# A change to a kernel

A Trainium2 kernel in raw Bass. Each change is traced through the code before it is run; then its result is given, and at the end why.

## The inputs

From the reference program:

~~~python
D_MODEL = 1024
BATCH = 1
SEQ = 1024
DEPTH = 2
DEC_BATCH = 8
DEC_SEQ = 1
PAST_LEN = 8192
PAGE_SIZE = 128
N_EVEN = (DEPTH + 1) // 2
N_ODD = DEPTH // 2
D_MIX = D_MODEL
D_HALF = D_MIX // 2
H_A = 4
DV_A = D_HALF // H_A
DK_A = DV_A // 2
GLA_RANK = 16
GLA_TAU = 16.0
H_B = 4
DV_B = D_HALF // H_B
DK_B = DV_B // 2
ROPE_BASE = 10000.0
H_C = 4
DK_C = D_HALF // H_C
DV_C = D_HALF // H_C
D_RG = D_HALF
RG_BLOCKS = 8
RG_BW = D_RG // RG_BLOCKS
RG_C = 8.0
CONV_W = 4
D_FF = (8 * D_MODEL + 3 * 256 - 1) // (3 * 256) * 256
CHUNK = 64
EPS = 1e-6
EVEN_SIZES = (H_A * DK_A, H_A * DK_A, H_A * DV_A, D_HALF, GLA_RANK,
              H_B * DK_B, H_B * DK_B, H_B * DV_B, D_HALF)
ODD_SIZES = (H_C * DK_C, H_C * DK_C, H_C * DV_C, H_C, H_C, H_C * DV_C, D_RG, D_RG)
D_IN_EVEN = sum(EVEN_SIZES)
D_IN_ODD = sum(ODD_SIZES)
kernel_name = "hybrid_gla_retnet_mlstm_rglru_step"
~~~

The reference program's inputs, by name, type and shape:

~~~text
x_prompt: float32 [1, 1024, 1024]
x_sample: float32 [8, 1, 1024]
state_gla: float32 [1, 8, 4, 64, 128]
state_ret: float32 [1, 8, 4, 64, 128]
state_mlstm_C: float32 [1, 8, 4, 128, 128]
state_mlstm_n: float32 [1, 8, 4, 128]
state_mlstm_m: float32 [1, 8, 4]
state_rglru_h: float32 [1, 8, 512]
state_rglru_conv: float32 [1, 8, 3, 512]
norm_mix: float32 [2, 1024]
norm_ffn: float32 [2, 1024]
norm_final: float32 [1024]
even_w_in: float32 [1, 1024, 3088]
even_w_lr: float32 [1, 16, 256]
even_b_lr: float32 [1, 256]
even_gn_gla: float32 [1, 512]
even_gn_ret: float32 [1, 512]
even_w_out: float32 [1, 1024, 1024]
odd_w_in: float32 [1, 1024, 3080]
ml_b_i: float32 [1, 4]
ml_b_f: float32 [1, 4]
odd_gn_ml: float32 [1, 512]
rg_conv_w: float32 [1, 4, 512]
rg_conv_b: float32 [1, 512]
rg_w_r: float32 [1, 8, 64, 64]
rg_b_r: float32 [1, 512]
rg_w_i: float32 [1, 8, 64, 64]
rg_b_i: float32 [1, 512]
rg_lam: float32 [1, 512]
odd_w_out: float32 [1, 1024, 1024]
ffn_w_up: float32 [2, 1024, 5632]
ffn_w_down: float32 [2, 2816, 1024]
~~~

## The kernel

This version passes the check below. Parts that the changes do not touch are left out, as marked.

~~~python
from contextlib import ExitStack
import numpy as np
import concourse.bass as bass
from concourse import mybir
F32 = mybir.dt.float32
F32R = mybir.dt.float32r
ALU = mybir.AluOpType
ACT = mybir.ActivationFunctionType
P = 128
D = 1024
KT = D // P
TP = 1024
NS = 8
NT = TP + NS
DFF = 2816
NF = DFF // P
NG = NF // 2
EPS = 1e-6
TAU = 16.0
HD = 128
DK = 64
# ... lines 22 to 25 left out
A, B = 0, 1
W = (512, 520)
C = 128
NC = 4
R0, R1, REF = 31, 95, 63
B_IN, B_OUT, B_FFN = 0, 24, 32
NB = B_FFN + 3 * NF
PC = {}
def _columns():
    at = 0
# ... lines 36 to 39 left out
        at += n
    return at
# ... lines 42 to 55 stand in the diff
                    add(("nrv", N_FFN[L, X]))
                add(("up", L, X, g, q))
                if q % 2:
                    add(("hh", L, X, g, q // 2))
                if q == 2:
                    add(("hl", L, X, g, 0))
                for s in at.get((g, q), ()):
# ... lines 63 to 71 stand in the diff
                        for s in at.get((g, 4), ()):
# ... lines 73 to 103 stand in the diff
            for ph in range(3):
                g, q = places[ph]
                at.setdefault((g + places[3][c], q), []).append((kind, X, c, ph))
        at.setdefault((places[0][0] + places[3][NC], places[0][1]), []).append((kind, X, NC, 0))
        return at
    def out(L, X, n, after):
        for m in range(KT):
            add(("out", L, X, m))
            if m:
                add(("xs", n, m - 1))
            for s in after.get(m, ()):
                add(s)
        add(("xs", n, KT - 1))
    def merge(*ds):
        at = {}
        for d in ds:
            for k, v in d.items():
                at.setdefault(k, []).extend(v)
        return at
    def mix(L, X):
        return [("mx", L, X, h) for h in range(8)]
# ... lines 125 to 166 left out
    at = {}
# ... lines 168 to 199 left out
        at = {}
# ... lines 201 to 207 left out
    def rows(X):
        return {(0, 0): [("r1", X, 0)], (0, 1): [("r1", X, 1)], (0, 2): [("r1", X, 2)], (1, 0): [("p1", X)]}
    projections(A, 4, recurrent(A))
    ffn(0, B, 5, merge(rows(A), scan("s1", A, ((0, 2), (0, 4), (1, 1), (1, 2, 4, 6, 8))),
                       {(9, 0): mix(1, A)[0:2], (9, 1): mix(1, A)[2:4], (9, 2): mix(1, A)[4:6], (9, 3): mix(1, A)[6:8]}))
    out(1, A, 6, {2: [("nrm", 5), ("nrv", 5)]})
# ... lines 214 to 227 stand in the diff
        it = order()
        self.u, self.bank, self.free, self.ev, self.evac = {}, {}, {}, {}, {}
        self.blocks, self.blk = [], {}
        used = [None] * 4
        count = {"D": 0, "A": 0}
        cur = 0
        n_units = 0
        src_first, src_end = [], []
        down = {}
        self.rs_end = {}
        rs_cur = {A: 0, B: 0}
        for x in it:
# ... lines 240 to 254 stand in the diff
            cur += nb
            self.u[x] = u
            self.bank[u] = b
            before = {"D": 0, "A": 0}
            for n in range(b, b + nb):
                if used[n] is not None:
                    e, c = self.ev[used[n]]
# ... lines 262 to 267 stand in the diff
            self.evac[x] = count[e]
            if k in ("sm", "in", "up"):
                rs_cur[X] = count[e]
            new = []
            if k == "sm":
                new = [("sm", x[1])]
            elif k == "in":
                new = [NB * x[1] + x[3]]
            elif k == "out":
                new = [NB * x[1] + B_OUT + x[3]]
# ... lines 278 to 292 stand in the diff
                    at = NB * x[1] + B_FFN + (8 + g * 6 if g < NG - 1 else 4 + (NG - 1) * 6)
                    new = [at, at + 1]
# ... lines 295 to 305 left out
        self.end = src_end
        self.n_units = n_units
        after = {}
# ... lines 309 to 318 left out
        assert sum(1 for x in out if x[0] == "w") == len(self.blocks)
    def done(self, x):
        return self.u[x] + 1
def build(nc, a, o):
    pl = Plan()
    ctx = ExitStack()
    with ctx:
        top = [nc.sbuf_base + (-nc.sbuf_base) % 64]
        def at(name, shape, dt, offset):
            return nc.alloc_sbuf_tensor_at(name, shape, dt, offset=offset, align_bytes=16)
# ... lines 329 to 335 left out
        U = KT * W[B] * 4
        RB = W[B] * 4
        rP, rQ, rSA, rSB = region(2 * U), region(2 * U), region(3 * U), region(3 * U)
        wreg = region(4 * 8192)
        wh = [at(f"wh{s}", [P, D], F32R, wreg + 8192 * s) for s in range(4)]
        wl = [at(f"wl{s}", [P, D], F32R, wreg + 8192 * s + 4096) for s in range(4)]
        wr = [at(f"wr{s}", [P, D], F32, wreg + 8192 * s + 4096) for s in range(4)]
        cc, par = sb("cc", NCC), sb("par", NPC)
        rs = [sb("rsA", W[A]), sb("rsB", W[B])]
# ... lines 345 to 350 left out
        xhA, xlA = at("xh0", [P, KT * W[A]], F32R, rP), at("xl0", [P, KT * W[A]], F32R, rP + U)
        xhB0, xlB0 = at("xh1", [P, KT * W[B]], F32R, rQ), at("xl1", [P, KT * W[B]], F32R, rQ + U)
# ... lines 353 to 358 stand in the diff
        hidh = at("hidh", [P, 4 * W[B]], F32R, rQ)
        hidl = at("hidl", [P, 4 * W[B]], F32R, rQ + 4 * RB)
        hf = at("hf", [P, 4 * W[B]], F32, rQ + 4 * RB)
# ... lines 362 to 364 left out
        for (L, X), b in sbase.items():
# ... lines 366 to 385 left out
        GS = tw("GS", 512, 27136)
# ... lines 387 to 392 left out
        vb = at("vb", [P, 8], F32, mreg + 688)
# ... lines 394 to 429 left out
        ps = ctx.enter_context(nc.psum_tensor("ps", [P, 8, 512], F32))
        def sem(name):
            return ctx.enter_context(nc.semaphore(name))
        s_w = [sem(f"w{s}") for s in range(4)]
        x_in = [sem(f"x_in{m}") for m in range(KT)]
        s_rsw = [sem(f"rsw{n}") for n in range(2)]
        s_prep = [sem(f"prep{X}") for X in (A, B)]
        s_ret = [sem(f"ret{X}") for X in (A, B)]
        s_rgc = [sem(f"rgc{X}") for X in (A, B)]
        (s_const, s_par, s_warm, s_smp, s_smp1, s_odd, s_st0, s_ss0, s_st1, s_ss1, s_rgo, s_y) = (sem(n) for n in (
# ... lines 440 to 445 stand in the diff
            "si", "sr", "hh", "hl", "ga", "mh", "ml", "fin"))
        (s_lf, s_ln, s_lg, s_fx, s_cos, s_rot, s_glr) = (sem(n) for n in ("lf", "ln", "lg", "fx", "cos", "rot", "glr"))
        (s_sc, s_tr, s_kt, s_o, s_kv, s_p, s_m, s_on, s_st, s_var, s_e, s_tok, s_std, s_qk, s_F) = (sem(n) for n in (
            "sc", "tr", "kt", "o", "kv", "p", "m", "on", "st", "var", "e", "tok", "std", "qk", "F"))
        (s_qt, s_pk, s_km, s_kvs, s_sf, s_sn, s_qo, s_q1, s_qm, s_q2, s_qm2, s_q3, s_q4, s_qx) = (sem(n) for n in (
            "qt", "pk", "km", "kvs", "sf", "sn", "qo", "q1", "qm", "q2", "qm2", "q3", "q4", "qx"))
        (s_ra, s_rb, s_rp, s_rc, s_re, s_pt, s_pa, s_pw) = (sem(n) for n in (
            "ra", "rb", "rp", "rc", "re", "pt", "pa", "pw"))
        (s_bc, s_ty, s_kt1, s_in, s_o1, s_ar, s_my, s_pp, s_y1, s_v1, s_d, s_tk1, s_it, s_s1) = (sem(n) for n in (
            "bc", "ty", "kt1", "in", "o1", "ar", "my", "pp", "y1", "v1", "d", "tk1", "it", "s1"))
        (s_xc, s_lam, s_lam2, s_th, s_rat, s_rsq, s_ru) = (sem(n) for n in ("xc", "lam", "lam2", "th", "rat", "rsq", "ru"))
# ... lines 457 to 465 stand in the diff
            return t[:, j * W[X]:(j + 1) * W[X]]
        def cut(ap, X):
            return ap if X == A else ap.rearrange("p (c w) -> p c w", c=2)
        def bank(b, X, first=0, end=P):
# ... lines 470 to 472 left out
        def heads(t, X, first, n, lo, hi, e=slice(0, P)):
# ... lines 474 to 481 left out
        def source_ready(eng, n, m):
            X = NORMS[n][0]
# ... lines 484 to 492 stand in the diff
            return 16 if L == 0 else 36
        def side_by_side(s):
# ... lines 495 to 503 left out
        def _(sp):
# ... lines 505 to 522 left out
            def transfer(name, m=None):
# ... lines 524 to 584 left out
                elif name == "smp1out":
                    sp.wait_ge(s_sn1, NS)
                    sp.dma_start(o["ss_odd"].rearrange("b p n -> p b n"),
# ... lines 588 to 593 stand in the diff
                    sp.wait_ge(s_unit, pl.done(("out", 0, A, KT - 1)))
                sp.wait_ge(s_evd, pl.evac["in", 0, X, j])
# ... lines 596 to 599 left out
            def final(m):
                sp.wait_ge(s_fin, m + 2)
                src = x[A][:].rearrange("p (m t) -> p m t", m=KT)
                sp.dma_start(o["yT"][:, m:m + 2, 0:W[A]], src[:, m:m + 2, :]).then_inc(s_y, 16)
            def final_half(c):
                src = x[B][:].rearrange("p (m t) -> p m t", m=KT)
                for m in range(0, KT, 2):
                    sp.wait_ge(s_fin, KT * (1 + c) + m + 2)
                    sp.dma_start(o["yT"][:, m:m + 2, 512 + 260 * c:772 + 260 * c],
                                 src[:, m:m + 2, 260 * c:260 * c + 260]).then_inc(s_y, 16)
            for k, *v in pl.items:
                if k == "w":
                    weights(v[0])
                elif k == "dma":
# ... lines 614 to 619 stand in the diff
                    final_half(v[0])
            sp.wait_ge(s_st0, 16)
            sp.wait_ge(s_ss0, 16)
            sp.wait_ge(s_st1, 32)
            sp.wait_ge(s_ss1, 48)
# ... lines 625 to 627 left out
        def _(pe):
            started = set()
            def banks_free(u):
                ge(pe, s_evd, pl.free[u]["D"])
                ge(pe, s_eva, pl.free[u]["A"])
            def weights_ready(u):
                for n in pl.blk[u]:
                    pe.wait_ge(s_hi, n + 1)
                    if n < 3:
                        pe.wait_ge(s_lod, n + 1)
                    else:
                        pe.wait_ge(s_lo, n - 2)
# ... lines 640 to 648 stand in the diff
                s, b = pl.blk[u][0] % 4, pl.bank[u]
                sh, sl = src
# ... lines 651 to 685 left out
            def on_x(u, X, n, cols):
                fresh = None
                if n not in started:
                    started.add(n)
                    fresh = lambda k: x_tile_ready(n, k)
                dense(u, X, cols, split_of(n), fresh)
            def on_mix(u, L, X):
# ... lines 693 to 728 stand in the diff
                pe.wait_ge(s_acce, 6)
                pe.matmul(ps[:, 6, 0:260], ones, rs[B][:, 0:260], start=True, stop=False)
# ... lines 731 to 926 left out
            for it in pl.items:
                k, *v = it
                u = pl.u.get(it)
                if it == ("sm", 0, A):
# ... lines 931 to 936 stand in the diff
                    norm_half_first()
                elif k == "nx":
# ... lines 939 to 983 left out
        def _(act):
            def weights_hi(n):
                w = block_cols(n)
                act.wait_ge(s_w[n % 4], 16 * (n // 4 + 1))
                raw, hi = wr[n % 4][:, 0:w], wh[n % 4][:, 0:w]
                if w == KT * 16:
                    raw, hi, _ = side_by_side(n % 4)
                act.activation(hi, raw, ACT.Copy).then_inc(s_hi, 1)
# ... lines 992 to 1002 stand in the diff
                ge(act, s_acc, KT * (n - 1) + m - 1)
                act.activation(sq[m % 2][:, 0:W[X]], src, ACT.Square).then_inc(s_sq, 1)
            def x_first(m):
                act.wait_ge(x_in[m], 16)
                act.activation(tile(xhA, m, A), tile(xraw[A], m, A), ACT.Copy, scale=pcol("gmix0", m)).then_inc(s_xh, 1)
# ... lines 1008 to 1010 left out
            def half_square(c, m):
# ... lines 1012 to 1014 left out
                act.wait_ge(s_evd, pl.evac["dh", c, B, m])
                if c and m > 5:
                    act.wait_ge(s_nrme, 1)
# ... lines 1018 to 1023 stand in the diff
                if c == 0:
                    act.activation(rs[B][:, e], ps[:, 6, 0:260], ACT.Sqrt, bias=pcol("eps"), scale=1.0 / D).then_inc(s_rse, 1)
# ... lines 1026 to 1083 left out
            def mix_hi(L, X, h):
# ... lines 1085 to 1094 left out
                dst, src = tile(mixh[L, X], h, X), tile(vm[L, X], h, X)
                if L == 0 or h < 4:
                    act.activation(dst, src, ACT.Copy, scale=pcol(f"gn{L}", h)).then_inc(s_mh, 1)
                else:
                    act.activation(dst, src, ACT.Copy).then_inc(s_mh, 1)
            def hidden_gate(it, X, q):
                act.wait_ge(s_evd, pl.evac[it])
# ... lines 1102 to 1108 stand in the diff
                if i == 0:
                    act.wait_ge(s_ra, X + 1)
                    act.activation(BB[X][0:4, 0:W[X]], BB[X][0:4, 0:W[X]], ACT.Exp, scale=-1.0)
                    act.drain()
                    act.activation(BB[X][0:4, 0:W[X]], BB[X][0:4, 0:W[X]], ACT.Ln, bias=1.0).then_inc(s_rb, 1)
                elif i == 2 and X == B:
                    act.wait_ge(s_rc, 2)
                    act.activation(rsm[0:4, :], rsm[0:4, :], ACT.Exp).then_inc(s_re, 1)
            def mlstm_columns(X):
                act.wait_ge(s_pt, X + 1)
                src = ps[:, 4, :].rearrange("p (c r) -> p c r", c=NC)
# ... lines 1120 to 1174 left out
            for it in pl.items:
                k, *v = it
                if k == "w":
                    weights_hi(v[0])
                elif k == "x0":
# ... lines 1180 to 1185 stand in the diff
                    norm_half(v[0])
                elif k == "xs":
# ... lines 1188 to 1225 left out
        def _(pool):
            def weights_lo(n):
# ... lines 1228 to 1232 left out
                if w == KT * 16:
                    raw, hi, lo = side_by_side(n % 4)
                pool.tensor_tensor(lo, raw, hi.bitcast(F32), ALU.subtract).then_inc(s_lo, 1)
            def x_squares(n, m):
# ... lines 1237 to 1240 left out
                if m == 0:
                    ge(pool, s_evd, pl.rs_end[n])
# ... lines 1243 to 1248 stand in the diff
                    return
# ... lines 1250 to 1256 stand in the diff
            def rotate(X, q):
                j = (2, 3, 6, 7)[q]
                pool.wait_ge(s_prep[X], 64)
                pool.wait_ge(s_evd, pl.evac["in", 0, X, j])
# ... lines 1261 to 1331 left out
            def rows(X):
                pool.wait_ge(s_ra, X + 1)
                pool.memset(RW[X][:], 0.0)
                pool.tensor_copy(h3(sel[X][0:4, :]), bcast(ident[0:4, 0:4], P))
                pool.memset(vt[X][:].rearrange("p (h n) -> p h n", h=4)[:, :, HD:HD + 1], 1.0)
                pool.drain()
                pool.sem_inc(s_rp, 1)
# ... lines 1339 to 1355 left out
            for k, *v in pl.items:
                if k == "w":
# ... lines 1358 to 1363 stand in the diff
                    rotate(*v)
                elif k == "s0i":
# ... lines 1366 to 1382 left out
        def _(v):
            def by_rs(it, dst, X, scale=None):
                u = pl.u[it]
                v.wait_ge(s_unit, u + 1)
                src = bank(pl.bank[u], X)
                if scale is None:
                    mm = v.tensor_tensor(cut(dst, X), src, cut(rs[X][:], X), ALU.mult)
                else:
                    mm = v.scalar_tensor_tensor(cut(dst, X), src, scale, cut(rs[X][:], X), ALU.mult, ALU.mult)
# ... lines 1392 to 1398 stand in the diff
                if n == 1:
# ... lines 1400 to 1405 stand in the diff
                raw, hi, lo = wr[n][:, 0:w], wh[n][:, 0:w], wl[n][:, 0:w]
                if w == KT * 16:
                    raw, hi, lo = side_by_side(n)
                v.tensor_tensor(lo, raw, hi.bitcast(F32), ALU.subtract).then_inc(s_lod, 1)
# ... lines 1410 to 1562 left out
            def gla_sample_end(i):
# ... lines 1564 to 1572 left out
                else:
# ... lines 1574 to 1578 left out
                    v.tensor_tensor(osb[:], osb[:], ors[:], ALU.mult)
                    v.drain()
# ... lines 1581 to 1588 stand in the diff
                else:
                    v.tensor_tensor(lo, src, hi, ALU.subtract).then_inc(s_ml, 1)
            def accumulate(it, L, X, m):
# ... lines 1592 to 1594 left out
                v.wait_ge(s_unit, u + 1)
                t = cut(tile(x[X], m, X), X)
                v.tensor_tensor(t, bank(pl.bank[u], X), t, ALU.add).then_inc(s_evd, 1)
            def up(it, L, X, g, q, n):
                if q % 2 == 0:
# ... lines 1600 to 1605 stand in the diff
                    v.wait_ge(s_sr, n)
                    v.wait_ge(s_unit, u + 1)
                    t = (2 * (g % 2) + q // 2) * W[X]
                    v.tensor_tensor(cut(hf[:, t:t + W[X]], X), bank(pl.bank[u], X), cut(sq[q // 2][:, 0:W[X]], X),
                                    ALU.mult).then_inc(s_evd, 1)
# ... lines 1611 to 1614 left out
            def rows(X, i):
# ... lines 1616 to 1875 left out
            for it in pl.items:
# ... lines 1877 to 1879 left out
                elif k == "x0":
# ... lines 1881 to 1886 stand in the diff
                    norm_half_first()
# ... lines 1888 to 1966 left out
    half = DK // 2
# ... lines 1968 to 1980 left out
    blocks, small = [], []
    for L in range(2):
# ... lines 1983 to 2000 left out
        up, dn = i["ffn_w_up"][L], i["ffn_w_down"][L]
# ... lines 2002 to 2015 left out
    for L in range(2):
# ... lines 2017 to 2081 left out
    return tuple(np.ascontiguousarray(x) for x in out)
~~~

## The check

Each version is built for the chip and then run in the instruction-level simulator with its race detector on. The run must end, and the outputs must be finite and agree with the reference within bounds. A version can fail by a data race, a semaphore race, a deadlock, NaN or inf, wrong values, a read of memory that it has not written, or a refusal by the build. The simulator fills memory that was never written with NaN and refuses most reads of bytes that still belong to an earlier tile. The race detector takes semaphore waits and drains, with what follows from them, as order. Queue order serves between TensorE's matmuls and transposes, except in the row-tile case below; on another engine it does not order a compute instruction's write after an earlier compute instruction's read, whatever the distance. It also counts as data races, when nothing orders them, two engines on one PSUM bank and 32-partition quadrant, reads included; two matmuls from different row tiles of one tiling mode into one bank and quadrant; and two Pool instructions in which different Q7 cores both read or both write the same 16 partitions, the cores being counted from each operand's start partition. A wait on an engine's compute instruction covers its earlier compute instructions. Most reads of SBUF or PSUM bytes last written under another tensor's name are refused, padding included.

## Change 1, to the kernel above

~~~diff
--- before.py
+++ after.py
@@ -42,14 +42,18 @@
 NPC = _columns()
 CC_ID, CC_ONE, CC_MASK, NCC = 0, 128, 256, 384
 NORMS = ((A, "gmix0"), (B, "gmix0"), (A, "gffn0"), (A, "gmix1"), (B, "gffn0"), (B, "gmix1"), (A, "gffn1"),
-         (A, None), (B, "gffn1"), (B, None))
+         (B, "gffn1"), (A, None), (B, None))
+LAST = 7
 IN1 = (12, 13, 14, 15, 20, 21, 22, 23, 0, 1, 2, 3, 4, 5, 6, 7, 8, 9, 10, 11, 16, 17, 18, 19)
 N_IN = {(0, A): 0, (0, B): 1, (1, A): 3, (1, B): 5}
-N_FFN = {(0, A): 2, (0, B): 4, (1, A): 6, (1, B): 8}
+N_FFN = {(0, A): 2, (0, B): 4, (1, A): 6, (1, B): 7}
+PIECE = (0, 1, 4, 5, 6, 7, 3)
+PSTEP = (0, 0, 1, 1, 2, 2, 3)
+PAIRS = ((0, 2), (4, 6), (6, 8), (3, 4))
 def order():
     it = []
     add = it.append
-    def ffn(L, X, n_next, at, halves=False):
+    def ffn(L, X, n_next, at):
         for g in range(NG):
             for q in range(4):
                 if g == 0 and q == 0 and (L, X) in ((0, A), (1, B)):
@@ -63,9 +67,13 @@
                     add(s)
                 if g == 0 and q == 0 and (L, X) in ((0, A), (1, B)):
                     add(("nrm", N_FFN[L, X]))
+            for s in at.get((g, "end"), ()):
+                add(s)
             if g:
                 for m in range(KT):
                     add(("down", L, X, g - 1, m))
+                    for s in at.get((g, "down", m), ()):
+                        add(s)
                     if m == 1:
                         add(("hl", L, X, g, 1))
                     if m == 3:
@@ -73,31 +81,53 @@
                             add(s)
             else:
                 add(("hl", L, X, g, 1))
-        if halves:
-            for c in range(2):
-                for m in range(KT):
-                    add(("dh", c, X, m))
-                    if m:
-                        add(("xe", c, m - 1))
-                    if c and m == 2:
-                        add(("ne", 0))
-                    if c and m == 4:
-                        add(("nr",))
-                    if c and m == 6:
-                        add(("nx", 4))
-                add(("xe", c, KT - 1))
-            add(("nx", 5))
-            add(("nx", 6))
-            add(("nx", 7))
-            add(("fe", 0))
-            add(("ne", 1))
-            add(("fe", 1))
-            return
         for m in range(KT):
             add(("down", L, X, NG - 1, m))
-            if m:
+            for s in at.get((NG, "down", m), ()):
+                add(s)
+            if m and n_next:
                 add(("xs", n_next, m - 1))
-        add(("xs", n_next, KT - 1))
+        if n_next:
+            add(("xs", n_next, KT - 1))
+    def last_ffn(at):
+        for f in range(NF):
+            g, kk = f // 2, f % 2
+            for i in range(7):
+                add(("sp", f, i))
+                if i == 1 and f and (kk or f == 2):
+                    add(("hl", 1, B, (f - 1) // 2, (f - 1) % 2))
+                for s in at.get((f, i), ()):
+                    add(s)
+            add(("hh", 1, B, g, kk))
+            if f + 2 < NF:
+                add(("wq", f + 2))
+            if kk and g:
+                for m in range(KT):
+                    add(("down", 1, B, g - 1, m))
+                    if m == 1:
+                        add(("hl", 1, B, g, 1))
+                    for s in at.get((f, "down", m), ()):
+                        add(s)
+                if g + 1 < NG:
+                    add(("wd", g + 1))
+        for c in range(2):
+            for m in range(KT):
+                add(("dh", c, B, m))
+                if m:
+                    add(("xe", c, m - 1))
+                if c and m == 2:
+                    add(("ne", 0))
+                if c and m == 4:
+                    add(("nr",))
+                if c and m == 6:
+                    add(("nx", 4))
+            add(("xe", c, KT - 1))
+        add(("nx", 5))
+        add(("nx", 6))
+        add(("nx", 7))
+        add(("fe", 0))
+        add(("ne", 1))
+        add(("fe", 1))
     def scan(kind, X, places):
         at = {}
         for c in range(NC):
@@ -214,14 +244,57 @@
     projections(B, 6, merge({1: [("dma", "rgB")]}, recurrent(B)))
     add(("dma", "oddB"))
     add(("dma", "rgout"))
-    ffn(1, A, 7, merge(rows(B), scan("s1", B, ((0, 2), (0, 4), (1, 0), (1, 2, 3, 4, 5))),
-                       {(6, 1): [("dma", "smp1")], (6, 2): [("u0",)], (7, 0): [("u1",)]},
-                       {p: [("us", 2 * i), ("us", 2 * i + 1)] for i, p in enumerate(((7, 2), (7, 4), (8, 1), (8, 3)))},
-                       {(8, 4): [("ue", 0), ("dma", "smp1out")], (9, 0): [("ue", 1)], (9, 2): mix(1, B)[0:2],
-                        (9, 3): mix(1, B)[2:4], (9, 4): mix(1, B)[4:6], (10, 0): mix(1, B)[6:8]}))
-    out(1, B, 8, {2: [("nrm", 7), ("nrv", 7)], 3: [("fin", 0), ("fin", 1)], 4: [("fo", 0), ("fin", 2), ("fin", 3)],
-                  5: [("fo", 2), ("fin", 4), ("fin", 5)], 6: [("fo", 4), ("fin", 6), ("fin", 7)], 7: [("fo", 6)]})
-    ffn(1, B, 9, {}, halves=True)
+    outs = []
+    for m in range(KT):
+        outs.append(("out", 1, B, m))
+        if m:
+            outs.append(("xs", LAST, m - 1))
+    outs += [("xs", LAST, KT - 1), ("wd", 0), ("lnw",)]
+    ffn(1, A, None, merge(rows(B), scan("s1", B, ((0, 2), (0, 4), (1, 0), (1, 2, 3, 4, 5))),
+                          {(6, 1): [("dma", "smp1")], (6, 2): [("u0",)], (7, 0): [("u1",)]},
+                          {p: [("us", 2 * i), ("us", 2 * i + 1)] for i, p in enumerate(((7, 2), (7, 4), (8, 1), (8, 3)))},
+                          {(8, 2): mix(1, B)[4:6], (8, 4): [("ue", 0), ("dma", "smp1out")], (9, 0): [("ue", 1)] + mix(1, B)[6:8],
+                           (9, 1): mix(1, B)[0:2], (9, 2): mix(1, B)[2:4], (9, "end"): outs,
+                           (9, "down", 2): [("nrm", LAST)], (9, "down", 3): [("nrv", LAST)],
+                           (9, "down", 6): [("xn", 0)], (9, "down", 7): [("xn", 1)],
+                           (10, 0): [("xn", 2), ("xn", 3), ("xh", 0)], (10, 1): [("xn", 4), ("xn", 5)],
+                           (10, 2): [("xn", 6), ("xn", 7), ("xh", 1)], (10, 3): [("xt", 0), ("xt", 1)], (10, "end"): [("wq", 0)],
+                           (10, "down", 1): [("xh", 3), ("xh", 2)], (10, "down", 3): [("xt", 2), ("xl", 0)],
+                           (10, "down", 4): [("xh", 4), ("xl", 1)], (10, "down", 5): [("xh", 5), ("wS", 0)],
+                           (10, "down", 6): [("wH", 0, 0), ("xl", 2), ("xh", 6)],
+                           (10, "down", 7): [("wq", 1), ("wH", 0, 1), ("xl", 3)], (NG, "down", 0): [("wH", 0, 2), ("xl", 4)],
+                           (NG, "down", 1): [("wH", 0, 3), ("xl", 5)], (NG, "down", 2): [("xl", 6)],
+                           (NG, "down", 5): [("wS", 1)]}))
+    at = {(0, i): [("wH", 1, i - 1)] for i in (1, 2, 3, 4)}
+    for f in range(2, NF):
+        if f == 2 or f % 2 == 0:
+            at.setdefault((f - 1, 3), []).append(("wS", f))
+            for j, i in enumerate((4, 5, 6)):
+                at.setdefault((f - 1, i), []).append(("wH", f, j))
+            at.setdefault((f, 0), []).append(("wH", f, 3))
+        elif f == 3:
+            at.setdefault((2, 3), []).append(("wS", f))
+            for j, i in enumerate((4, 5, 6)):
+                at.setdefault((2, i), []).append(("wH", f, j))
+            at.setdefault((3, 0), []).append(("wH", f, 3))
+        else:
+            at.setdefault((f - 2, "down", 3), []).append(("wS", f))
+            for j, m in enumerate((4, 5, 6, 7)):
+                at.setdefault((f - 2, "down", m), []).append(("wH", f, j))
+    at.setdefault((0, 5), []).append(("wD", 0, 0))
+    at.setdefault((0, 6), []).append(("wD", 0, 1))
+    for g in range(1, NG):
+        f = 2 * g + 2 if g + 1 < NG else 2 * g + 1
+        at.setdefault((f, 3) if g + 1 < NG else (f, 1), []).append(("wD", g, 0))
+        at.setdefault((f, 5) if g + 1 < NG else (f, 2), []).append(("wD", g, 1))
+    for m in range(KT):
+        at.setdefault((4 + m, 2), []).append(("xs", 8, m))
+    at.setdefault((12, 4), []).extend([("nrm", 8), ("nrv", 8)])
+    for m in range(0, KT, 2):
+        at.setdefault((14 + m // 2, 1), []).append(("fin", m))
+        at.setdefault((14 + m // 2, 4), []).append(("fin", m + 1))
+        at.setdefault((14 + m // 2, 6), []).append(("fo", m))
+    last_ffn(at)
     return it
 class Plan:
     def __init__(self):
@@ -240,15 +313,14 @@
             k = x[0]
             if k == "xs" and x[2] == 0:
                 self.rs_end[x[1]] = rs_cur[NORMS[x[1]][0]]
-            if k not in ("sm", "in", "z", "out", "up", "down", "dh", "rg", "s1"):
+            if k not in ("sm", "in", "z", "out", "up", "down", "dh", "rg", "s1", "sp"):
                 continue
             if k == "s1" and not (x[3] == 2):
                 continue
             u = n_units
             n_units += 1
-            X = {"sm": 2, "in": 2, "z": 1, "out": 2, "up": 2, "down": 2, "dh": 2, "rg": 1, "s1": 1}[k]
-            X = x[X]
-            nb = 1 if k == "dh" else 2 if X == B or k == "s1" else 1
+            X = B if k == "sp" else x[{"sm": 2, "in": 2, "z": 1, "out": 2, "up": 2, "down": 2, "dh": 2, "rg": 1, "s1": 1}[k]]
+            nb = 1 if k in ("dh", "sp") else 2 if X == B or k == "s1" else 1
             if nb == 2 and cur % 2:
                 cur += 1
             b = cur % 4
@@ -262,6 +334,17 @@
                     before[e] = max(before[e], c)
                 used[n] = u
             self.free[u] = before
+            if k == "sp":
+                i = x[2]
+                if i == 0:
+                    count["A"] += 1
+                    self.ev[u] = ("A", count["A"])
+                else:
+                    self.ev[u] = ("D", count["D"] + (0, 1, 2, 5, 3, 4, 6)[i])
+                    if i == 6:
+                        count["D"] += 6
+                self.evac[x] = self.ev[u][1]
+                continue
             e = "A" if k == "rg" else "D"
             count[e] += 1
             self.ev[u] = (e, count[e])
@@ -278,15 +361,8 @@
             elif k == "up":
                 g, q = x[3], x[4]
                 new = [NB * x[1] + B_FFN + (0 if g == 0 else 4 + (g - 1) * 6) + q]
-            elif k == "dh":
-                g = NG - 1
-                if x[1:] == (0, B, 0):
-                    new = [NB + B_FFN + 4 + g * 6, NB + B_FFN + 5 + g * 6]
-                    down["dh"] = [len(self.blocks), len(self.blocks) + 1]
-                else:
-                    for n in down["dh"]:
-                        src_end[n] = u
-                    self.blk[u] = down["dh"]
+            elif k == "dh" or k == "down" and x[1:3] == (1, B):
+                continue
             elif k == "down":
                 g = x[3]
                 if x[4] == 0:
@@ -353,6 +429,26 @@
         xhB, xlB = at("xh2", [P, KT * W[B]], F32R, rSA + U), at("xl2", [P, KT * W[B]], F32R, rSA + 2 * U)
         xraw = [at("xr0", [P, KT * W[A]], F32, rSB), at("xr1", [P, KT * W[B]], F32, rQ + U)]
         x = [at("xA", [P, KT * W[A]], F32, rQ + U), at("xB", [P, KT * W[B]], F32, rSA)]
+        Q = W[B] // 2
+        qat = [rSA + U + 4 * KT // 2 * Q * n for n in range(8)] + [rSB + 2 * U + 4 * KT // 2 * Q * n for n in range(4)]
+        qat += [rSB + 4 * KT // 2 * Q * n for n in range(2)]
+        xq = at("xq", [P, 4 * KT // 2 * Q], F32, qat[0])
+        lo_at = (qat[0], qat[2], qat[4], qat[1], qat[3], qat[5], qat[6])
+        hi_at = tuple(qat[7:14])
+        xqr = [at(f"xqr{i}", [P, KT // 2 * Q], F32, lo_at[i]) for i in range(7)]
+        xql = [at(f"xql{i}", [P, KT // 2 * Q], F32R, lo_at[i]) for i in range(7)]
+        xqh = [at(f"xqh{i}", [P, KT // 2 * Q], F32R, hi_at[i]) for i in range(7)]
+        wset = ((rP, rP + 16384), (wreg + 16384, wreg))
+        wqr = [at(f"wqr{s}", [P, 4096], F32, wset[s][0]) for s in range(2)]
+        wql = [at(f"wql{s}", [P, 4096], F32R, wset[s][0]) for s in range(2)]
+        wqh = [at(f"wqh{s}", [P, 4096], F32R, wset[s][1]) for s in range(2)]
+        dbase = rSB + 2 * 4 * KT // 2 * Q
+        dwh = [at(f"dwh{s}", [P, D], F32R, dbase + 8192 * s) for s in range(2)]
+        dwl = [at(f"dwl{s}", [P, D], F32R, dbase + 8192 * s + 4096) for s in range(2)]
+        dwr = [at(f"dwr{s}", [P, D], F32, dbase + 8192 * s + 4096) for s in range(2)]
+        gsum = at("gsum", [P, W[B]], F32, dbase + 16384)
+        p1, usum = at("p1", [P, Q], F32, dbase + 16384 + RB), at("usum", [P, Q], F32, dbase + 16384 + RB + 4 * Q)
+        assert dbase + 16384 + 2 * RB <= rSB + 2 * U
         def split_of(n):
             X = NORMS[n][0]
             return (xhA, xlA) if X == A else (xhB0, xlB0) if n == 1 else (xhB, xlB)
@@ -440,6 +536,10 @@
             "const", "par", "warm", "smp", "smp1_in", "odd", "st0", "ss0", "st1", "ss1", "rgo", "yout"))
         (s_hi, s_lo, s_unit, s_evd, s_eva, s_xh, s_xl, s_sq, s_acc, s_nrm, s_nq) = (sem(n) for n in (
             "whi", "wlo", "unit", "evd", "eva", "xh", "xl", "sq", "acc", "nrm", "nq"))
+        s_wq = [sem(f"wq{s}") for s in range(2)]
+        s_wd = [sem(f"wd{s}") for s in range(2)]
+        (s_wsum, s_qhi, s_qlo, s_dhi, s_dlo, s_xn, s_xqh, s_xql, s_gsi, s_hm) = (sem(n) for n in (
+            "wsum", "qhi", "qlo", "dhi", "dlo", "xn", "xqh", "xql", "gsi", "hm"))
         (s_lod, s_sq0, s_acc0, s_sqe, s_acce, s_nrme, s_rse) = (sem(n) for n in (
             "wlod", "sq0", "acc0", "sqe", "acce", "nrme", "rse"))
         (s_si, s_sr, s_hh, s_hl, s_ga, s_mh, s_ml, s_fin) = (sem(n) for n in (
@@ -457,9 +557,13 @@
         (s_u1, s_u2, s_u3, s_u4, s_u5, s_u6, s_u7, s_u8, s_uo, s_pk1, s_km1, s_kv1, s_sf1, s_sn1, s_ux) = (sem(n) for n in (
             "u1", "u2", "u3", "u4", "u5", "u6", "u7", "u8", "uo", "pk1", "km1", "kv1", "sf1", "sn1", "ux"))
         ident, ones, mask = (cc[:, n:n + 128] for n in (CC_ID, CC_ONE, CC_MASK))
-        XI = {0: 0, 1: 1, 2: 2, 3: 3, 4: 4, 5: 5, 6: 6, 8: 7}
+        XI = {0: 0, 1: 1, 2: 2, 3: 3, 4: 4, 5: 5, 6: 6}
+        XH = (0, 1, 3, 2, 4, 5, 6)
+        XQ = tuple(XH.index(i) for i in range(7))
         FI = {(0, A): 0, (0, B): 1, (1, A): 2, (1, B): 3}
         MI = {(0, A): 0, (0, B): 8, (1, A): 16, (1, B): 24}
+        def mixed(L, X, h):
+            return MI[L, X] + ((h + 4) % 8 if (L, X) == (1, B) else h) + 1
         def pcol(name, j=0, p=P):
             return par[0:p, PC[name] + j:PC[name] + j + 1]
         def tile(t, j, X):
@@ -484,9 +588,8 @@
             if n < 2:
                 eng.wait_ge(x_in[m], 16 * (n + 1))
                 return tile(xraw[X], m, X)
-            unit = {2: ("out", 0, A, m), 4: ("out", 0, B, m), 6: ("out", 1, A, m), 8: ("out", 1, B, m),
-                    3: ("down", 0, A, NG - 1, m), 5: ("down", 0, B, NG - 1, m), 7: ("down", 1, A, NG - 1, m),
-                    9: ("down", 1, B, NG - 1, m)}[n]
+            unit = {2: ("out", 0, A, m), 4: ("out", 0, B, m), 6: ("out", 1, A, m), 7: ("out", 1, B, m),
+                    3: ("down", 0, A, NG - 1, m), 5: ("down", 0, B, NG - 1, m), 8: ("down", 1, A, NG - 1, m)}[n]
             eng.wait_ge(s_evd, pl.evac[unit])
             return tile(x[X], m, X)
         def small_cols(L):
@@ -588,6 +691,24 @@
                                  Cs[:].rearrange("p (b n) -> p b n", b=NS)).then_inc(s_ss1, 16)
                     sp.dma_start(o["n_s"], nin[:]).then_inc(s_ss1, 16)
                     sp.dma_start(o["m_all"], ms[0:4, 0:9]).then_inc(s_ss1, 16)
+            def weight_set(f):
+                if f == 0:
+                    sp.wait_ge(s_unit, pl.done(("up", 1, A, NG - 1, 3)))
+                elif f == 1:
+                    sp.wait_ge(s_unit, pl.done(("down", 1, A, NG - 2, KT - 1)))
+                else:
+                    sp.wait_ge(s_unit, pl.done(("sp", f - 2, 6)))
+                b = NB + B_FFN + (2 * f if f < 2 else 4 + (f // 2 - 1) * 6 + 2 * (f % 2))
+                for i in range(2):
+                    sp.dma_start(wqr[f % 2][:, i * D:(i + 1) * D], a["wblk"][b + i]).then_inc(s_wq[f % 2], 16)
+            def down_blocks(g):
+                if g == 0:
+                    sp.wait_ge(s_unit, pl.done(("out", 1, B, KT - 1)))
+                else:
+                    sp.wait_ge(s_unit, pl.done(("down", 1, B, g - 1, KT - 1)))
+                b = NB + B_FFN + (8 + g * 6 if g < NG - 1 else 4 + (NG - 1) * 6)
+                for i in range(2):
+                    sp.dma_start(dwr[i][:], a["wblk"][b + i]).then_inc(s_wd[i], 16)
             def swapped(X, q):
                 j = (2, 3, 6, 7)[q]
                 if X == B:
@@ -614,6 +735,10 @@
                     transfer(*v)
                 elif k == "rs":
                     swapped(*v)
+                elif k == "wq":
+                    weight_set(v[0])
+                elif k == "wd":
+                    down_blocks(v[0])
                 elif k == "fo":
                     final(v[0])
                 elif k == "fe":
@@ -640,9 +765,9 @@
             def x_tile_ready(n, k):
                 pe.wait_ge(s_xh, KT * XI[n] + k + 1)
                 pe.wait_ge(s_xl, KT * XI[n] + k + 1)
-            def mix_tile_ready(n, k):
-                pe.wait_ge(s_mh, n + k + 1)
-                pe.wait_ge(s_ml, n + k + 1)
+            def mix_tile_ready(L, X, k):
+                pe.wait_ge(s_mh, mixed(L, X, k))
+                pe.wait_ge(s_ml, mixed(L, X, k))
             def dense(u, X, cols, src, ready):
                 weights_ready(u)
                 banks_free(u)
@@ -693,36 +818,61 @@
                 fresh = None
                 if (L, X) not in started:
                     started.add((L, X))
-                    fresh = lambda k: mix_tile_ready(MI[L, X], k)
+                    fresh = lambda k: mix_tile_ready(L, X, k)
                 dense(u, X, P, (mixh[L, X], mixl[L, X]), fresh)
+            def product(u, f, i):
+                pe.wait_ge(s_qhi, 4 * f + PSTEP[i] + 1)
+                pe.wait_ge(s_qlo, 4 * f + PSTEP[i] + 1)
+                if f == 0:
+                    pe.wait_ge(s_xqh, XQ[i] + 1)
+                    pe.wait_ge(s_xql, i + 1)
+                banks_free(u)
+                b = pl.bank[u]
+                for k in range(KT // 2):
+                    w, e = slice(PIECE[i] * 512 + k * P, PIECE[i] * 512 + (k + 1) * P), slice(k * Q, (k + 1) * Q)
+                    for wt, xt, first, end in ((wqh[f % 2], xqh[i], k == 0, False), (wqh[f % 2], xql[i], False, False),
+                                               (wql[f % 2], xqh[i], False, k == KT // 2 - 1)):
+                        mm = pe.matmul(ps[:, b, 0:Q], wt[:, w], xt[:, e], start=first, stop=end)
+                mm.then_inc(s_unit, 1)
+            def down_weights(u, L, X, g, k):
+                if (L, X) == (1, B):
+                    return dwh[k], dwl[k]
+                s = pl.blk[u][k] % 4
+                return wh[s], wl[s]
+            def down_ready(u, L, X, g):
+                if (L, X) == (1, B):
+                    pe.wait_ge(s_dhi, 2 * g + 2)
+                    pe.wait_ge(s_dlo, 2 * g + 2)
+                else:
+                    weights_ready(u)
+                pe.wait_ge(s_hh, FI[L, X] * NF + 2 * g + 2)
+                pe.wait_ge(s_hl, FI[L, X] * NF + 2 * g + 2)
             def down(u, L, X, g, m):
                 if m == 0:
-                    weights_ready(u)
-                    pe.wait_ge(s_hh, FI[L, X] * NF + 2 * g + 2)
-                    pe.wait_ge(s_hl, FI[L, X] * NF + 2 * g + 2)
+                    down_ready(u, L, X, g)
                 banks_free(u)
                 b = pl.bank[u]
                 for k in range(2):
-                    s, w = pl.blk[u][k] % 4, slice(m * P, (m + 1) * P)
+                    hi, lo_ = down_weights(u, L, X, g, k)
+                    w = slice(m * P, (m + 1) * P)
                     t = (2 * (g % 2) + k) * W[X]
-                    for wt, xt, first, end in ((wh[s], hidh, k == 0, False), (wh[s], hidl, False, False),
-                                               (wl[s], hidh, False, k == 1)):
+                    for wt, xt, first, end in ((hi, hidh, k == 0, False), (hi, hidl, False, False),
+                                               (lo_, hidh, False, k == 1)):
                         for c, lo, n in pieces(X):
                             mm = pe.matmul(ps[:, b + c, 0:n], wt[:, w], xt[:, t + lo:t + lo + n], start=first, stop=end)
                 mm.then_inc(s_unit, 1)
             def down_half(u, c, m):
                 g = NG - 1
                 if (c, m) == (0, 0):
-                    weights_ready(u)
-                    pe.wait_ge(s_hh, FI[1, B] * NF + 2 * g + 2)
-                    pe.wait_ge(s_hl, FI[1, B] * NF + 2 * g + 2)
+                    down_ready(u, 1, B, g)
                 banks_free(u)
                 b = pl.bank[u]
                 for k in range(2):
-                    s, w = pl.blk[u][k] % 4, slice(m * P, (m + 1) * P)
+                    hi, lo_ = down_weights(u, 1, B, g, k)
+                    w = slice(m * P, (m + 1) * P)
                     t = (2 * (g % 2) + k) * W[B] + 260 * c
-                    for wt, xt, first, end in ((wh[s], hidh, k == 0, False), (wh[s], hidl, False, False),
-                                               (wl[s], hidh, False, k == 1)):
+                    for wt, xt, first, end in ((hi, hidh, k == 0, False), (hi, hidl, False, False),
+                                               (lo_, hidh, False, k == 1)):
                         mm = pe.matmul(ps[:, b, 0:260], wt[:, w], xt[:, t:t + 260], start=first, stop=end)
                 mm.then_inc(s_unit, 1)
             def norm_half_first():
@@ -931,6 +1081,8 @@
                     first_units(u)
                 elif it == ("in", 0, A, 0):
                     pass
+                elif k == "sp":
+                    product(u, *v)
                 elif k == "dh":
                     down_half(u, v[0], v[2])
                 elif it == ("ne", 0):
@@ -992,11 +1144,9 @@
             def x_split(n, m):
                 X, g = NORMS[n]
                 src = source_ready(act, n, m)
-                if g:
+                if g and n != LAST:
                     if n == 4:
                         act.wait_ge(s_ss0, 16)
-                    if n == 8:
-                        act.wait_ge(s_ss1, 48)
                     act.activation(tile(split_of(n)[0], m, X), src, ACT.Copy, scale=pcol(g, m)).then_inc(s_xh, 1)
                 if n == 1:
                     act.wait_ge(s_acc0, KT)
@@ -1018,6 +1168,29 @@
                 elif m > 1:
                     act.wait_ge(s_acce, 6 * c + m - 1)
                 act.activation(half_of(c, m), tile(x[B], m, B)[:, e], ACT.Square).then_inc(s_sqe, 1)
+            def quarter_hi(i):
+                act.wait_ge(s_xn, (1, 2, 4, 3, 2, 3, 5)[i])
+                act.activation(xqh[i][:], xqr[i][:], ACT.Copy).then_inc(s_xqh, 1)
+            def set_hi(f, j):
+                if j in (0, 3):
+                    act.wait_ge(s_wq[f % 2], 32 * (f // 2 + 1))
+                else:
+                    act.wait_ge(s_wsum, f + 1)
+                if (f, j) == (1, 0):
+                    act.wait_ge(s_unit, pl.done(("down", 1, A, NG - 1, KT - 1)))
+                e = slice(512 * PAIRS[j][0], 512 * PAIRS[j][1])
+                act.activation(wqh[f % 2][:, e], wqr[f % 2][:, e], ACT.Copy).then_inc(s_qhi, 1)
+            def down_hi(g, k):
+                act.wait_ge(s_wd[k], 16 * (g + 1))
+                act.activation(dwh[k][:], dwr[k][:], ACT.Copy).then_inc(s_dhi, 1)
+            def first_product(it, f, i):
+                act.wait_ge(s_unit, pl.u[it] + 1)
+                if f:
+                    act.wait_ge(s_evd, pl.evac["sp", f - 1, 4])
+                act.activation(p1[:], ps[:, pl.bank[pl.u[it]], 0:Q], ACT.Copy).then_inc(s_eva, 1)
+            def gate_sum(f):
+                act.wait_ge(s_evd, pl.evac["sp", f, 4])
+                act.activation(gsum[:], gsum[:], ACT.Silu).then_inc(s_gsi, 1)
             def norm_half(c):
                 e = slice(260 * c, 260 * c + 260)
                 act.wait_ge(s_nrme, c + 1)
@@ -1102,7 +1275,10 @@
                 t = sq[q // 2][:, 0:W[X]]
                 act.activation(t, t, ACT.Silu).then_inc(s_si, 1)
             def hidden_hi(L, X, g, k):
-                act.wait_ge(s_evd, pl.evac["up", L, X, g, 2 * k + 1])
+                if (L, X) == (1, B):
+                    act.wait_ge(s_hm, 2 * g + k + 1)
+                else:
+                    act.wait_ge(s_evd, pl.evac["up", L, X, g, 2 * k + 1])
                 t = slice((2 * (g % 2) + k) * W[X], (2 * (g % 2) + k + 1) * W[X])
                 act.activation(hidh[:, t], hf[:, t], ACT.Copy).then_inc(s_hh, 1)
             def rows(X, i):
@@ -1180,6 +1356,18 @@
                     x_first(v[0])
                 elif k == "q0x":
                     x_first_square(v[0])
+                elif k == "lnw":
+                    act.activation(vb[:, 0:1], pcol("eps"), ACT.Ln)
+                elif k == "xh":
+                    quarter_hi(v[0])
+                elif k == "wH":
+                    set_hi(*v)
+                elif k == "wD":
+                    down_hi(*v)
+                elif k == "sp" and v[1] == 0:
+                    first_product(it, *v)
+                elif k == "sp" and v[1] == 4:
+                    gate_sum(v[0])
                 elif k == "xe":
                     half_square(*v)
                 elif k == "ne":
@@ -1243,6 +1431,18 @@
                     pool.tensor_copy(rs[X][:], t).then_inc(s_acc, 1)
                 else:
                     pool.tensor_tensor(rs[X][:], rs[X][:], t, ALU.add).then_inc(s_acc, 1)
+            def set_lo(f, j):
+                pool.wait_ge(s_qhi, 4 * f + j + 1)
+                pool.wait_ge(s_wsum, f + 1)
+                for n in range(*PAIRS[j]):
+                    e = slice(512 * n, 512 * n + 512)
+                    last = pool.tensor_tensor(wql[f % 2][:, e], wqr[f % 2][:, e], wqh[f % 2][:, e].bitcast(F32), ALU.subtract)
+                last.then_inc(s_qlo, 1)
+            def down_lo(g, k):
+                pool.wait_ge(s_dhi, 2 * g + k + 1)
+                for e in (slice(0, 512), slice(512, 1024)):
+                    last = pool.tensor_tensor(dwl[k][:, e], dwr[k][:, e], dwh[k][:, e].bitcast(F32), ALU.subtract)
+                last.then_inc(s_dlo, 1)
             def half_squares(c, m):
                 e = slice(260 * c, 260 * c + 260)
                 if m > (3 if c else 5):
@@ -1250,7 +1450,7 @@
                 pool.drain()
                 pool.wait_ge(s_sqe, KT * c + m + 1)
                 if m == 0:
-                    pool.wait_ge(s_evd, pl.evac["up", 1, B, NG - 1, 2])
+                    pool.wait_ge(s_xn, 2)
                     pool.tensor_copy(rs[B][:, e], half_of(c, 0)).then_inc(s_acce, 1)
                 else:
                     pool.tensor_tensor(rs[B][:, e], rs[B][:, e], half_of(c, m), ALU.add).then_inc(s_acce, 1)
@@ -1358,6 +1558,10 @@
                     weights_lo(v[0])
                 elif k == "xs":
                     x_squares(*v)
+                elif k == "wH":
+                    set_lo(*v)
+                elif k == "wD":
+                    down_lo(*v)
                 elif k == "xe":
                     half_squares(*v)
                 elif k == "rot":
@@ -1392,7 +1596,7 @@
                 mm.then_inc(s_evd, 1)
             def x_split(n, m):
                 X, g = NORMS[n]
-                if not g:
+                if not g or n == LAST:
                     return
                 src = source_ready(v, n, m)
                 v.wait_ge(s_xh, KT * XI[n] + m + 1)
@@ -1400,6 +1604,65 @@
                     v.wait_ge(s_sq, m + 1)
                 v.scalar_tensor_tensor(tile(split_of(n)[1], m, X), src, pcol(g, m),
                                        tile(split_of(n)[0], m, X).bitcast(F32), ALU.mult, ALU.subtract).then_inc(s_xl, 1)
+            def scaled(m):
+                kh, k = m // 4, m % 4
+                half = KT // 2 * Q
+                dst = xq[:, 2 * half * kh:2 * half * (kh + 1)].rearrange("p (t c) -> p t c", t=2)[:, :, k * Q:(k + 1) * Q]
+                mm = v.scalar_tensor_tensor(dst, cut(tile(x[B], m, B), B), pcol("gffn1", m), cut(rs[B][:], B), ALU.mult, ALU.mult)
+                if k == 3:
+                    mm.then_inc(s_xn, 1)
+            def quarter_sum(i):
+                v.drain()
+                b11, b12, b21, b22 = xqr[0][:], xqr[3][:], xqr[1][:], xqr[4][:]
+                if i == 0:
+                    v.tensor_tensor(xqr[5][:], b22, b12, ALU.subtract)
+                    v.drain()
+                    v.tensor_tensor(b12, b12, b11, ALU.subtract).then_inc(s_xn, 1)
+                elif i == 1:
+                    v.tensor_tensor(xqr[2][:], b22, xqr[3][:], ALU.subtract).then_inc(s_xn, 1)
+                else:
+                    v.tensor_tensor(xqr[6][:], xqr[2][:], b21, ALU.subtract).then_inc(s_xn, 1)
+            def quarter_lo(i):
+                v.drain()
+                v.wait_ge(s_xqh, XQ[i] + 1)
+                v.tensor_tensor(xql[i][:], xqr[i][:], xqh[i][:].bitcast(F32), ALU.subtract).then_inc(s_xql, 1)
+            def set_sums(f):
+                a11, a12, a21, a22, s2, s1, s4, s3 = (wqr[f % 2][:, 512 * n:512 * n + 512] for n in range(8))
+                v.drain()
+                v.wait_ge(s_wq[f % 2], 32 * (f // 2 + 1))
+                v.tensor_tensor(s1, a21, a22, ALU.add)
+                v.tensor_tensor(s3, a11, a21, ALU.subtract)
+                v.drain()
+                v.tensor_tensor(s2, s1, a11, ALU.subtract)
+                v.drain()
+                v.tensor_tensor(s4, a12, s2, ALU.subtract).then_inc(s_wsum, 1)
+            def products_sum(it, f, i):
+                if i == 0:
+                    return
+                u = pl.u[it]
+                src = ps[:, pl.bank[u], 0:Q]
+                t = (2 * (f // 2 % 2) + f % 2) * W[B]
+                v.drain()
+                if i == 1:
+                    v.wait_ge(s_eva, pl.evac["sp", f, 0])
+                v.wait_ge(s_unit, u + 1)
+                if i == 1:
+                    v.tensor_tensor(gsum[:, 0:Q], src, p1[:], ALU.add).then_inc(s_evd, 1)
+                elif i == 2:
+                    v.tensor_tensor(usum[:], src, p1[:], ALU.add).then_inc(s_evd, 1)
+                elif i == 3:
+                    v.tensor_tensor(p1[:], src, usum[:], ALU.add)
+                elif i == 4:
+                    v.tensor_tensor(gsum[:, Q:2 * Q], src, p1[:], ALU.add).then_inc(s_evd, 1)
+                elif i == 5:
+                    v.tensor_tensor(usum[:], src, usum[:], ALU.add).then_inc(s_evd, 1)
+                    v.drain()
+                    v.tensor_tensor(hf[:, t + Q:t + 2 * Q], ps[:, pl.bank[pl.u["sp", f, 3]], 0:Q], usum[:], ALU.add).then_inc(s_evd, 1)
+                else:
+                    v.tensor_tensor(hf[:, t:t + Q], usum[:], src, ALU.subtract).then_inc(s_evd, 1)
+                    v.drain()
+                    v.wait_ge(s_gsi, f + 1)
+                    v.tensor_tensor(hf[:, t:t + 2 * Q], hf[:, t:t + 2 * Q], gsum[:], ALU.mult).then_inc(s_hm, 1)
             def weights_lo(n):
                 w = block_cols(n)
                 v.wait_ge(s_hi, n + 1)
@@ -1581,8 +1844,7 @@
                     v.tensor_tensor(heads(vm[0, B], B, 0, 8, 512, 520), osb[:].rearrange("p (b h) -> p h b", b=NS),
                                     heads(gt[0, B], B, 0, 8, 512, 520), ALU.mult).then_inc(s_qx, 1)
             def mix_lo(L, X, h):
-                n = MI[L, X] + h + 1
-                v.wait_ge(s_mh, n)
+                v.wait_ge(s_mh, mixed(L, X, h))
                 src, hi, lo = tile(vm[L, X], h, X), tile(mixh[L, X], h, X).bitcast(F32), tile(mixl[L, X], h, X)
                 if L == 0 or h < 4:
                     v.scalar_tensor_tensor(lo, src, pcol(f"gn{L}", h), hi, ALU.mult, ALU.subtract).then_inc(s_ml, 1)
@@ -1600,6 +1862,8 @@
                     v.drain()
                     if (L, X, g, q) == (1, A, 0, 0):
                         v.wait_ge(s_rgo, 64)
+                    if (L, X, g, q) == (1, A, NG - 1, 0):
+                        v.wait_ge(s_acc, KT * LAST)
                     by_rs(it, sq[q // 2][:, 0:W[X]], X)
                 else:
                     u = pl.u[it]
@@ -1881,6 +2145,16 @@
                     x_first(z[0])
                 elif k == "q0x":
                     x_first_square(z[0])
+                elif k == "xn":
+                    scaled(z[0])
+                elif k == "xt":
+                    quarter_sum(z[0])
+                elif k == "xl":
+                    quarter_lo(z[0])
+                elif k == "wS":
+                    set_sums(z[0])
+                elif k == "sp":
+                    products_sum(it, *z)
                 elif k == "dh":
                     accumulate_half(it, z[0], z[2])
                 elif k == "nr":
~~~

### Trace

1. The diff, in order.
 - `NORMS`, `LAST = 7`, `N_FFN`, `PIECE`, `PSTEP`, `PAIRS`: norm 7 becomes (B, "gffn1"), norm 8 becomes (A, None).
 - `order`: `ffn` loses `halves`; `last_ffn` emits 22 × 7 `sp` items, then the `dh` tail. `outs` moves `out(1,B)` into `ffn(1,A)` at (9,"end").
 - `Plan`: `sp` takes one PSUM bank; (1,B) `down` and `dh` leave the block stream.
 - Allocation: `xq`, `xqr`, `xql`, `xqh`, `wqr/wql/wqh`, `dwh/dwl/dwr`, `gsum`, `p1`, `usum`, laid over rSA, rSB, rP and wreg.
 - New semaphores `s_wq`, `s_wd`, `s_wsum`, `s_qhi`, `s_qlo`, `s_dhi`, `s_dlo`, `s_xn`, `s_xqh`, `s_xql`, `s_gsi`, `s_hm`; `XI`, `mixed`, `source_ready`.
 - SP: `weight_set`, `down_blocks`. PE: `product`, `down_weights`, `down_ready`.
 - ACT: `quarter_hi`, `set_hi`, `down_hi`, `first_product`, `gate_sum`, `lnw`, `hidden_hi`. Pool: `set_lo`, `down_lo`, `half_squares`. DVE: `scaled`, `quarter_sum`, `quarter_lo`, `set_sums`, `products_sum`, `mix_lo`, an `s_acc` wait in `up`.

2. Mix order. `mixed` for (1,B) gives 24 + ((h+4)%8) + 1, so h=4 gives 25, h=7 gives 28, h=0 gives 29, h=3 gives 32. The order emits `mix[4:6]`, `mix[6:8]`, `mix[0:2]`, `mix[2:4]`, which increments `s_mh` and `s_ml` in exactly that sequence. Counts agree.

3. PSUM counting in `Plan`. For one f, the evac offsets on `s_evd` are (1→1, 2→2, 3→5, 4→3, 5→4, 6→6). `products_sum` increments once at i=1, 2 and 4, twice at i=5, once at i=6, and never at i=3. Is the bank of product 3 released too early? It is read again at i=5, by the second add, the fifth increment, which matches offset 5. With four banks, f=0 takes b, b+1, b+2, b+3, b, b+1, b+2, and the next f's product 0 takes b+3, waiting for offset 5. No cycle appears, since i=5 needs only product 5, earlier on PE.

4. `p1`, `usum`, `gsum`. ACT writes `p1` at i=0 after `pl.evac["sp", f - 1, 4]`, which covers the last DVE read of `p1`. DVE waits `s_eva` before reading it at i=1. `p1` is rewritten at i=3 after `v.drain()`. `gsum` is completed at i=4; ACT applies Silu after that evac, and DVE waits `s_gsi` ≥ f+1 before the product. The next write of `gsum` follows a drain. These accesses are ordered.

5. Weight sets. `wqr[0]` is at rP, length 16384, with `wql[0]` over the same bytes and `wqh[0]` at rP+16384; 32768 fits in 2U = 33280. f=0 waits for the last (1,A) `up`, the last printed reader of `xhA`. f=1 loads wreg+16384 after `down(1,A,9)`, and the `set_hi` write into wreg waits `down(1,A,10)`. Which slots the last blocks occupy depends on the number of `sm` blocks, whose line is left out; four would put the last pair in slots 0 and 1. Names stay consistent: DMA and `set_sums` write `wqr`, both splitters read `wqr`, and `wql` is written before PE reads it. `dwr`/`dwl` follow the same pattern.

6. Hidden tiles. `hf` for f at t = (2*(g%2)+k)*520 is rewritten after `down(g-2)`, which DVE has accumulated, waiting on its `s_unit`. `hidden_hi` waits `s_hm` ≥ f+1. DVE then writes `hidl` over `hf` under its own name, and PE reads `hidl`. Ordered, and read under the name that wrote it.

7. Addresses of the activations. Q = 260, so a quarter is 4·4·260 = 4160 bytes, and U = 16640 = 4 quarters. `qat[0..7]` fill rSA+U to rSA+3U, `qat[8..11]` fill rSB+2U to rSB+3U, `qat[12..13]` fill rSB to rSB+8320. `dbase` is rSB+8320, and its end is 8320+16384+4160 = 28864 ≤ 33280. `xq` starts at `qat[0]` with 4160 fp32, which covers q0 to q3. `scaled(m)` writes row kh: m=0 writes columns 0..259 of q0 and of q1; m=3 writes their last 260; m=4..7 do the same for q2 and q3. So b11, b12, b21, b22 sit in q0, q1, q2, q3.

8. Readers of those bytes. `lo_at` is (q0, q2, q4, q1, q3, q5, q6), so `xqr0`=q0, `xqr3`=q1, `xqr1`=q2, `xqr4`=q3. The geometry of the four quarters is right. But `scaled` writes through the view `xq[:, ...]`, tensor name "xq", and every reader uses a different tensor made by a separate `at(f"xqr{i}", ...)`. Does anything write q0 to q3 under the `xqr` name before the read? For q0 the writers in the new code are `scaled` (as `xq`) and `quarter_lo(0)` (as `xql0`), the latter after `s_xqh` ≥ 1. Nothing writes `xqr0` at all. The same holds for `xqr1` and `xqr4`; `xqr3` is first written by `quarter_sum(0)`, which reads it in the same instruction.

9. First trip over that read. Items at (10,0): `("xn",2), ("xn",3), ("xh",0)`. DVE's m=3 write raises `s_xn` to 1. ACT's `quarter_hi(0)` waits `s_xn` ≥ 1 and executes `act.activation(xqh[0][:], xqr[0][:], ACT.Copy)`: a read of bytes last written under "xq", by tensor "xqr0". The check refuses most reads of bytes last written under another tensor's name. The synchronisation is correct; the name is not. The next reads, `quarter_sum(0)` with `b22, b12` and `quarter_hi(1)`, meet the same refusal. `hi.bitcast(F32)` reads elsewhere are views of one tensor and are a different matter.

10. Remaining waits. `s_xn` goes 1, 2 by `scaled`, 3 by `quarter_sum(0)`, 4 and 5 by the others; `quarter_hi` waits (1,2,4,3,2,3,5), fitting its order 0,1,3,2,4,5,6. `quarter_lo` waits through `XQ`, the positions in `XH`. `PSTEP` for pieces 0,1,4,5,6,7,3 gives 0,0,1,1,2,2,3, which agrees with `PAIRS`. `rs[B]` is overwritten by `half_squares` only after `s_xn` ≥ 2, past the last `scaled`. The `s_acc` value 56 is reached by norm 7's squares. No stuck wait shows.

11. Weighing. Placement of `sbase` tiles under rSA and rSB, and the other users of `vb`, are not printed and carry no finding. The read in step 9 is met on every schedule, before any `sp` product runs. The forecast is a refused read at `quarter_hi(0)` or its DVE neighbour.

Verdict before the run: it reads memory that it has not written, or goes out of bounds (chance of passing: 14 in 100).

### Result

The version read memory that it had not written, or went out of bounds.

~~~text
RuntimeError: Attempt to read data for sbuf tensor xqr0_80 (id: 37) accessed memory that's potentially conflicting with
  - xq_79 (line 404, 
~~~

## Trying a fix

Step 9 found this fault: `xqr0_80` (id 37) is refused against `xq_79`, allocated at line 404; the message is cut after that. A repair must write all four quarters under the readers' names, so `scaled`, their sole writer, is the place.

~~~diff
--- before.py
+++ after.py
@@ -433,5 +433,4 @@
         qat = [rSA + U + 4 * KT // 2 * Q * n for n in range(8)] + [rSB + 2 * U + 4 * KT // 2 * Q * n for n in range(4)]
         qat += [rSB + 4 * KT // 2 * Q * n for n in range(2)]
-        xq = at("xq", [P, 4 * KT // 2 * Q], F32, qat[0])
         lo_at = (qat[0], qat[2], qat[4], qat[1], qat[3], qat[5], qat[6])
         hi_at = tuple(qat[7:14])
@@ -1607,7 +1606,8 @@
             def scaled(m):
                 kh, k = m // 4, m % 4
-                half = KT // 2 * Q
-                dst = xq[:, 2 * half * kh:2 * half * (kh + 1)].rearrange("p (t c) -> p t c", t=2)[:, :, k * Q:(k + 1) * Q]
-                mm = v.scalar_tensor_tensor(dst, cut(tile(x[B], m, B), B), pcol("gffn1", m), cut(rs[B][:], B), ALU.mult, ALU.mult)
+                for t in range(2):
+                    dst = xqr[(0, 3, 1, 4)[2 * kh + t]][:, k * Q:(k + 1) * Q]
+                    e = slice(t * Q, (t + 1) * Q)
+                    mm = v.scalar_tensor_tensor(dst, tile(x[B], m, B)[:, e], pcol("gffn1", m), rs[B][:, e], ALU.mult, ALU.mult)
                 if k == 3:
                     mm.then_inc(s_xn, 1)
~~~

Quarters 0 to 3 are now written as `xqr[0]`, `xqr[3]`, `xqr[1]` and `xqr[4]`, the names that `quarter_hi` and `quarter_sum` read. The increment stays on the second instruction, whose completion covers the earlier ones, so `s_xn` still counts 1 and 2. Addresses and space are unchanged. The risk is a race or refusal hidden behind the first stop, likely in regions whose tiles are left out. Chance of passing: 72 in 100.

The patched version failed with a data race.

~~~text
RaceCondition: Single-core race (core 0)
READ(wqh0_104) without proper synchronization with prior op WRITE(wqh0_104) which is Activation instruction #971, but this READ is only synchronized with Activation instructions through #970.
Prior Instruction I-20134 : ACT Activation wait:S[wq0]>=96 out=[dt.float32r@wqh0_104_set+1536:[[4096, 128], [1, 512]]] in=[dt.float32@wqr0_100_set+1536:[[4096, 128], [1, 512]], 0, 1, 0] func=ActivationFunctionType.Copy  update:S[qhi]++1
Current Instruction I-15348 :  PE Matmult wait:S[evd]>=574 out=[dt.float32@ps_set+1024:[[4096, 128], [1, 260]]] in=[dt.float32r@xqh6_99_set:[[1040, 128], [1, 260]], dt.float32r@wqh0_104_set+1536:[[4096, 128], [1, 128]]] start_tensor_calc=True stop_tensor_calc=False tile_size=(128, 128) tile_position=(0, 0) 
~~~

### A second try, on top of the first

The first patch held: `xqr0` is no longer refused. The new race was hidden behind it. The ACT write's `wq0`>=96 and column 1536 make it `set_hi(4, 3)`, read by product 6 (`xqh6`). `order` puts `("wH", 4, 3)` at (4, 0), after the four `wH` of f=5 at (3, "down", 4..7). It makes count 24 of `s_qhi`, while `product` waits for 20. It must come before them, at (f - 1, 6). The same slip in order sits in the `wd` items: set 1 is never loaded. `wd(2)` waits for down 1, which needs `wD(1)`, which waits for a second load. So `wd(g)` must follow down g - 1, and the last `wD` must follow its load.

~~~diff
--- before.py
+++ after.py
@@ -109,6 +109,8 @@
                     for s in at.get((f, "down", m), ()):
                         add(s)
-                if g + 1 < NG:
-                    add(("wd", g + 1))
+                add(("wd", g))
+                if g + 1 == NG:
+                    add(("wD", g, 0))
+                    add(("wD", g, 1))
         for c in range(2):
             for m in range(KT):
@@ -272,5 +274,5 @@
             for j, i in enumerate((4, 5, 6)):
                 at.setdefault((f - 1, i), []).append(("wH", f, j))
-            at.setdefault((f, 0), []).append(("wH", f, 3))
+            at.setdefault((f - 1, 6), []).append(("wH", f, 3))
         elif f == 3:
             at.setdefault((2, 3), []).append(("wS", f))
@@ -284,8 +286,7 @@
     at.setdefault((0, 5), []).append(("wD", 0, 0))
     at.setdefault((0, 6), []).append(("wD", 0, 1))
-    for g in range(1, NG):
-        f = 2 * g + 2 if g + 1 < NG else 2 * g + 1
-        at.setdefault((f, 3) if g + 1 < NG else (f, 1), []).append(("wD", g, 0))
-        at.setdefault((f, 5) if g + 1 < NG else (f, 2), []).append(("wD", g, 1))
+    for g in range(1, NG - 1):
+        at.setdefault((2 * g + 2, 3), []).append(("wD", g, 0))
+        at.setdefault((2 * g + 2, 5), []).append(("wD", g, 1))
     for m in range(KT):
         at.setdefault((4 + m, 2), []).append(("xs", 8, m))
~~~

`s_qhi` and `s_qlo` now rise in the order of f and piece, so the wait for 20 covers `set_hi(4, 3)`. Each of the eleven down pairs is loaded once, after its predecessor's last product, and split before its own; `s_wd` reaches 176. The risk is a later fault not yet reached, likely in the final norms, whose code is partly left out, or in the numeric bound. Chance of passing: 66 in 100.

The patched version passed the check.

The run confirms the rename and the second try's edits together; of these only the rename ran alone, and nothing ran on a chip. The second try's edits cure the race and the `wd` cycle; the rename only satisfies the name rule. Moving f=2 was needless. Try 1's "sole writer" is false: `quarter_sum(0)` also writes `xqr3`. Neither "A repair must write" nor "It must come before them" holds: readers could use `xq`, or f=5 come later. `wd(0)` has no predecessor: it follows `out`.

## Why change 1 failed

The first refusal follows the check's rule on names. Before the change, PE read `xh2` and `xl2`, which `x_split` wrote under those names. A chip would not be harmed by this read: address and dtype agree, and `s_xn` orders write before read. That follows from the code.

The first twenty increments of `s_qhi` include the first of f=5 and lack the fourth of f=4. `s_qlo` had the same gap, since Pool walks the same items. On a chip the matmul could read piece 3 before its split was written. Before the change, `s_hi` rose once per block, in block order, for the wait `n + 1`.

The `wd` cycle is a third fault, by the rule that a wait needs a producer that does not wait for the waiter.

The trace in hindsight. Steps 8 and 9 decided the first refusal.

The last sentence of step 10 is false: "No stuck wait shows." The order emitted `("wd", 0)` and then `("wd", g + 1)` for g = 1 to 9, so 2 to 10. `down_hi(1, 0)` needs `s_wd[0]` ≥ 32, but only 16 arrives: `down_blocks(2)` waits for `down` 1, which needs `s_dhi` ≥ 4. That is a certain deadlock by the code; no run reached it. Moving `wd` alone would not have been enough: `wD` of set 10 at (21, 1) would wait for a load that follows `down` 9, and hold back `gate_sum(21)` and with it the Vector engine. The patched version puts that split after its load.

Step 10 also matched `PSTEP` with `PAIRS` inside one set, and did not compare the order of one set's `wH` items with the next set's. The race lay there.

Step 5 left the slots open, resting on left-out lines; the check passed with those waits kept.

To carry over. When tensors are laid over one another at fixed offsets, list for each name who writes it under that name before its first read. For each block or piece handled in a loop, write out the emitted items in order across iterations, and compare indices and order with the counts waited for.
